# A change to a kernel

A Trainium2 kernel in raw Bass for eight cores. Each change is traced through the code before it is run; then its result is given, and at the end why.

## The inputs

From the reference program:

~~~python
D_MODEL = 1024
BATCH = 16
SEQ = 2048
DEPTH = 2
EPS = 1e-6
POOL_WINDOWS = (2, 4, 8, 16)
POOL_GROUPS = 4
POOL_DH = D_MODEL // 8
POOL_WIDTH = POOL_GROUPS * POOL_DH
CONV_WIDTH = D_MODEL // 2
CONV_K = 3
AB_IN = POOL_WIDTH + 3 * CONV_WIDTH
AB_OUT = POOL_WIDTH + CONV_WIDTH
SGU_CHUNK = 128
SGU_GROUPS = 4
SGU_DH = D_MODEL // 8
SGU_WIDTH = SGU_GROUPS * SGU_DH
SB_HEADS = 8
SB_DH = 64
SB_WIDTH = SB_HEADS * SB_DH
SB_BLOCK = 128
CD_IN = 2 * SGU_WIDTH + 3 * SB_WIDTH
CD_OUT = SGU_WIDTH + SB_WIDTH
D_FF = 4 * D_MODEL
N_AB = (DEPTH + 1) // 2
N_CD = DEPTH // 2
kernel_name = 'hybrid_pool_conv_sgu_stickbreak_trunk'
def setup_inputs(seed: int = 0) -> dict:
    key = jax.random.key(seed)
    ks = jax.random.split(key, 20)
    nrm = jax.random.normal
    f32 = jnp.float32
    res_scale = 1.0 / math.sqrt(2 * DEPTH)
    return {
        'x': nrm(ks[0], (BATCH, SEQ, D_MODEL), f32),
        'mix_norm_g': 1.0 + 0.01 * nrm(ks[1], (DEPTH, D_MODEL), f32),
        'mlp_norm_g': 1.0 + 0.01 * nrm(ks[2], (DEPTH, D_MODEL), f32),
        'ab_w_in': nrm(ks[3], (N_AB, D_MODEL, AB_IN), f32) * D_MODEL ** -0.5,
        'pool_w': nrm(ks[4], (N_AB, POOL_GROUPS, POOL_DH, POOL_DH), f32) * POOL_DH ** -0.5,
        'pool_scale': 1.0 + 0.02 * nrm(ks[5], (N_AB, POOL_GROUPS, POOL_DH), f32),
        'conv_w': nrm(ks[6], (N_AB, CONV_K, CONV_WIDTH), f32) * CONV_K ** -0.5,
        'conv_b': 0.01 * nrm(ks[7], (N_AB, CONV_WIDTH), f32),
        'ab_w_out': nrm(ks[8], (N_AB, AB_OUT, D_MODEL), f32) * AB_OUT ** -0.5 * res_scale,
        'cd_w_in': nrm(ks[9], (N_CD, D_MODEL, CD_IN), f32) * D_MODEL ** -0.5,
        'sgu_norm_g': 1.0 + 0.01 * nrm(ks[10], (N_CD, SGU_WIDTH), f32),
        'sgu_norm_b': 0.01 * nrm(ks[11], (N_CD, SGU_WIDTH), f32),
        'sgu_w': nrm(ks[12], (N_CD, SGU_GROUPS, SGU_CHUNK, SGU_CHUNK), f32) * SGU_CHUNK ** -0.5,
        'sgu_b': 1.0 + 0.01 * nrm(ks[13], (N_CD, SGU_GROUPS, SGU_CHUNK), f32),
        'cd_w_out': nrm(ks[14], (N_CD, CD_OUT, D_MODEL), f32) * CD_OUT ** -0.5 * res_scale,
        'mlp_w1': nrm(ks[15], (DEPTH, D_MODEL, D_FF), f32) * D_MODEL ** -0.5,
        'mlp_w2': nrm(ks[16], (DEPTH, D_FF, D_MODEL), f32) * D_FF ** -0.5 * res_scale,
        'final_norm_g': 1.0 + 0.01 * nrm(ks[17], (D_MODEL,), f32),
    }
~~~

## The kernel

This version passes the check below. Parts that the changes do not touch are left out, as marked.

~~~python
import contextlib
import numpy as np
import concourse.bass as bass
import concourse.mybir as mybir
from concourse.bass_utils import run_bass_kernel_spmd
F32 = mybir.dt.float32
BF16 = mybir.dt.bfloat16
AF = mybir.ActivationFunctionType
ALU = mybir.AluOpType
NCORES = 8
SEQ = 2048
D = 1024
NSEQ = 2
EPS = 1e-6
RING = 16
HT = 1024
NT = 2
NST = 10
NW = 2
NWT = 8
NB1 = 108
NB2 = 72
NBLK = NB1 + NB2
NCF = 128
ZB = (0, 1, 2)
NRMB = (3, 4)
DB = (5, 6, 7)
MIXW = 0.35
AVLAG = 10
def _blk(W, col0):
    return np.ascontiguousarray(
        W[:, col0:col0 + 128].reshape(8, 128, 128).transpose(1, 0, 2)).reshape(128, 1024)
def _mov(W, col0):
    m = np.ascontiguousarray(
        W[:, col0:col0 + 512].reshape(8, 128, 512).transpose(1, 0, 2)).reshape(128, 4, 1024)
    return [np.ascontiguousarray(m[:, i]) for i in range(4)]
def _mlp_blocks(inp, l):
    w1 = inp["mlp_w1"][l]
    w2 = inp["mlp_w2"][l]
    out = []
    for p in range(2):
        for j in range(16):
            out.append(_blk(w1, (p * 16 + j) * 128))
        for c in range(8):
            for q in range(2):
                r0 = p * 2048 + q * 1024
                out.append(_blk(w2[r0:r0 + 1024], c * 128))
    return out
def _prep_weights(inp):
# ... lines 50 to 73 left out
    def col8(v):
        return v.reshape(8, 128).T
# ... lines 76 to 90 left out
    cg = np.concatenate([
        np.tile(inp["sgu_norm_g"][0].reshape(1, 512), (128, 1)),
        np.tile(inp["sgu_norm_b"][0].reshape(1, 512), (128, 1)),
        np.tile(inp["sgu_b"][0].reshape(1, 512), (128, 1)),
# ... lines 95 to 101 left out
    tril = np.tile((j <= k).astype(np.float32), (1, 4))
    sg = np.concatenate([wT, tril], axis=1).astype(np.float32)
    return dict(wblk=wblk, cf=cf, cb=cb, sg=sg, cg=cg)
class Port:
    def __init__(self, eng, sem):
        self.eng = eng
        self.sem = sem
        self.seen = {}
    def wait_ge(self, name, v):
        if v > self.seen.get(name, 0):
            self.eng.wait_ge(self.sem[name], v)
            self.seen[name] = v
class Plan:
    def __init__(self):
# ... lines 116 to 119 left out
        self.pend = []
        self.blk_next = self.blk_use = self.blk_done = 0
        self.bank_rr = 0
        self.bank_out = [None] * 3
        self.nst = self.nfree = self.nsq = self.nrm = self.nvb = 0
        self.st_end = [[] for _ in range(NST)]
        self.vb_end = [0] * 4
        self.sq_end = [0] * 4
        self.rm_end = [[], []]
        self.slot_end = [0] * RING
        self.slot_use = [0] * RING
        self.h_in = [[None] * NT for _ in range(8)]
        self.h_out = [[[] for _ in range(NT)] for _ in range(8)]
        self.xn_v = [[("xn", 0)] * 8 for _ in range(NT)]
        self.xn_mm = [0] * NT
        self.xn_st = [None] * NT
        self.xn_out = [[None] * 8 for _ in range(NT)]
        self.hid_out = [[None] * 8 for _ in range(NT)]
        self.cg_end = []
        self.mix_v = [[None] * 16 for _ in range(NT)]
        self.mix_mm = [0] * NT
        self.mix_cs = [0] * NT
        self.mixer_pl = 0
        self.q_v = [[0] * NT for _ in range(4)]
        self.k_v = [[0] * 4 for _ in range(4)]
        self.V_v = [0] * 16
        self.hsp_v = {}
        self.md = {}
        self.unit = 0
        self.qslot = 3
        self.q_end = [0] * 4
        self.w_end = [0] * NWT
        self.w_own = [None] * NWT
    def up(self, name, by=1):
        self.n[name] = self.n.get(name, 0) + by
        return self.n[name]
    def now(self, name):
        return self.n.get(name, 0)
    def put(self, k, **f):
        f["k"] = k
        self.steps.append(f)
        return f
    def later(self, d, fn, key=None):
        self.pend.append((self.tick + d, self.seq, key, fn))
        self.seq += 1
    def _go(self, item):
        self.pend.remove(item)
        item[3]()
    def step(self):
        self.tick += 1
        while True:
            due = [p for p in self.pend if p[0] <= self.tick]
            if not due:
                break
            self._go(min(due, key=lambda p: p[:2]))
    def need(self, key):
        while any(p[2] == key for p in self.pend):
            self._go(min(self.pend, key=lambda p: p[:2]))
    def prefetch(self, upto=None, after=None):
        while self.blk_next < min(self.blk_done + RING, len(self.blk_seq)) and (upto is None or self.blk_next < upto):
            gb = self.blk_next
            if gb == 2:
                self.put("ldcb", after=after)
            slot = gb % RING
            self.slot_use[slot] = self.up(("ring", slot), 16)
            self.put("ldw", slot=slot, b=self.blk_seq[gb], after=after, mm=self.slot_end[slot])
            self.blk_next += 1
    def take(self, n):
        if self.blk_use + n > self.blk_next:
            self.need("ldw")
        gb = self.blk_use
        self.blk_use += n
        assert self.blk_use <= self.blk_next, (self.blk_use, self.blk_next, self.blk_done)
        return [((gb + i) % RING, self.slot_use[(gb + i) % RING]) for i in range(n)]
    def release(self, n=1):
        def go():
            self.blk_done += n
            self.prefetch()
        self.later(2, go, "ldw")
    def open_bank(self):
        b = self.bank_rr
        self.bank_rr = (b + 1) % 3
        return dict(bank=DB[b], free=self.bank_out[b], slot_b=b)
    def dense(self, k, by, of, t, slots, bank=None, half=None, **f):
        b = bank or self.open_bank()
        mm = self.now("mm") + 1 if half == 0 else self.up("mm")
        for sl, _ in slots:
            self.slot_end[sl] = mm
        need = None
        if of == "xn":
            need = list(self.xn_v[t])
            self.xn_mm[t] = mm
        elif of == "mix":
            need = self.mix_v[t][8:16] if half == 1 else self.mix_v[t][0:8]
            self.mix_mm[t] = mm
        g = self.put(k, bank=b["bank"], free=b["free"], of=of, t=t, slots=slots, need=need, mm=mm, half=half, **f)
        if half != 0:
            g["ev"] = self.up(by)
            self.bank_out[b["slot_b"]] = (by, g["ev"])
        return g
    def stile(self):
        i = self.nst
        self.nst = (i + 1) % NST
        return i
    def rtile(self):
        i = self.nfree
        self.nfree = (i + 1) % 3
        return 7 + i
    def setup(self):
        self.put("ones")
        self.up("cst", 1 + NW)
        for c in range(8):
            self.load_x(0, 0, c, 0, ("sp", "act")[c % 2])
            if c == 1:
                self.put("ldcf")
        for gb in range(RING):
            self.prefetch(gb + 1, after=5 if gb < 2 else 7)
        for c in range(8):
            self.load_x(0, 0, c, 1, "sp", wring=5)
        self.put("ldsg")
    def load_cg(self):
        self.up("cg", 16)
        self.put("ldcg", diff=2 * self.unit)
    def setup_late(self):
        self.load_cg()
        self.put("wmt")
        self.wmt_v = self.up("pl")
    def load_x(self, s, f, c, t, eng="sp", wring=None):
        self.h_in[c][t] = (("h", c, t), self.up(("h", c, t), 16))
        self.put("ldx", s=s, f=f, c=c, t=t, eng=eng, wring=wring, out=self.h_out[c][t])
        self.h_out[c][t] = []
    def load_h(self, s, f, c, t):
        self.h_in[c][t] = (("h", c, t), self.up(("h", c, t), 16))
        self.put("ldh", s=s, f=f, c=c, t=t, out=self.h_out[c][t], hs=self.hsp_v[s, f, c, t])
        self.h_out[c][t] = []
    def spill_h(self, s, f, c, t):
        v = self.up(("hs", c, t), 16)
        self.hsp_v[s, f, c, t] = v
        dev = self.h_in[c][t]
        self.later(3, lambda: self.put("sph", s=s, f=f, c=c, t=t, dev=dev), ("ld", c, t))
        self.h_out[c][t] = self.h_out[c][t] + [(("hs", c, t), v)]
    def load_next(self, nxt, c, t):
        if nxt is None:
            return
        kind, s, f = nxt
        if kind == 1:
            self.load_x(s, f, c, t, "act")
        else:
            self.load_h(s, f, c, t)
    def load_mix(self, s, f, t):
        self.later(4, lambda: self._load_mix(s, f, t), ("mx", t))
    def _load_mix(self, s, f, t):
        v = self.up(("mx", t), 16)
        self.put("ldm", s=s, f=f, t=t, mm=self.mix_mm[t], cs=self.mix_cs[t], md=[self.md[s, f, c, t] for c in (0, 4, 5, 6, 7)])
        self.mix_v[t][0:8] = [(("mx", t), v)] * 8
    def store_xn(self, t):
        v = self.up(("xs", t), 16)
        xn = self.xn_v[t][7]
        self.later(3, lambda: self.put("stx", t=t, xn=xn))
        self.xn_st[t] = (("xs", t), v)
    def load_xn(self, t):
        v = self.up(("xl", t), 16)
        self.put("ldn", t=t, mm=self.xn_mm[t], xs=self.xn_st[t])
        self.xn_v[t] = [(("xl", t), v)] * 8
    def norm_sum(self, c, t, d=1, lag=2):
# ... lines 285 to 287 left out
        m = self.nrm % 2
        self.need(("ld", c, t))
        def square():
            i = self.nsq % 4
# ... lines 292 to 294 left out
            sq = self.up("sq")
            self.put("square", c=c, t=t, i=i, h=self.h_in[c][t], one=one0)
            def summ():
                one = self.up("one")
                self.put("sum", c=c, i=i, sq=sq, m=m, free=self.rm_end[m])
                if c == 7:
                    self.put("rms", m=m, one=one, ln=self.up("ln"))
                    self.rms_v = self.up("rms")
                    self.rms_m = m
            self.later(lag, summ, key)
        self.later(d, square, key)
    def norm_apply(self, t, gcol, final=None, nxt=None, every=2, spill=False):
        self.need(("sum", t))
        rms, m = self.rms_v, self.rms_m
        ends = []
        self.rm_end[m] = ends
        def apply(k):
            g = gcol + k
            if final is None:
                v = ("xn", self.up("xn"))
                xs = [e for e in (self.xn_st[t], self.xn_out[t][k]) if e]
                self.put("apply", c=k, t=t, g=g, m=m, rms=rms, mm=self.xn_mm[t], xs=xs)
                self.xn_v[t][k] = v
                self.h_out[k][t] = self.h_out[k][t] + [v]
            else:
                place = "h" if nxt is None or nxt[0] == 1 else ("xn" if k < 4 else "hid")
                v = ("fin", self.up("fin"))
                e = (("out", k, t), self.up(("out", k, t), 16))
                w = self.put("final", c=k, t=t, g=g, m=m, rms=rms, s=final[0], f=final[1], fin=v[1], place=place,
                             mm=max(self.xn_mm[t], self.mix_mm[t]))
                self.later(2, lambda: self.put("store", c=k, t=t, s=w["s"], f=w["f"], fin=w["fin"], place=place), ("ld", k, t))
                self.h_out[k][t] = self.h_out[k][t] + [e if place == "h" else v]
                if place == "xn":
                    self.xn_out[t][2 * k] = self.xn_out[t][2 * k + 1] = e
                elif place == "hid":
                    self.hid_out[t][2 * k - 8] = self.hid_out[t][2 * k - 7] = e
            if k == 7:
                ends.append(v)
                if spill:
                    self.store_xn(t)
            late = 9 + k // every if final is not None and place == "h" else 3
            self.later(late, lambda: self.load_next(nxt, k, t), ("ld", k, t))
        for k in range(8):
            self.later(1 + k // every, (lambda k: (lambda: apply(k)))(k), ("xn", t))
    def out_proj(self, before=None, after=None, order=tuple(range(8))):
        slots = self.take(8)
        for t in range(NT):
            if before is not None:
                before(t)
            self.need(("mx", t))
            for c in range(8):
                self.need(("ld", c, t))
                g = self.dense("res", "dev", "mix", t, [slots[c]], c=c, order=order, h=self.h_in[c][t])
                self.h_in[c][t] = ("dev", g["ev"])
# ... lines 349 to 352 left out
                yield 1
            after(t)
    def mlp(self, gcol, fin, after, reload=False):
        for p in range(2):
            slots = self.take(16)
            for t in range(NT):
                self.need(("xn", t))
                free = self.mix_mm[t]
                cs = self.mix_cs[t]
                for j in range(16):
                    r = self.rtile()
                    by_act = j % 2 == 1
                    g = self.dense("up", "aev", "xn", t, [slots[j]], c=j, r=r, rfree=self.st_end[r], mix=free, cs=cs,
                                   by_act=by_act, pl=self.mixer_pl, ho=self.hid_out[t][j - 8] if j >= 8 else None)
                    self.mix_v[t][j] = v = ("hia", self.up("hia")) if by_act else ("hid", self.up("hid"))
                    self.st_end[r] = [v]
                    self.step()
# ... lines 370 to 372 left out
            if p == 1 and reload:
                self.later(3, lambda: self.load_xn(0))
                self.later(5, lambda: self.load_xn(1))
            slots = self.take(16)
            for t in range(NT):
# ... lines 378 to 390 left out
                if p == 1:
                    after(t)
        for i in range(7):
            self.st_end[i] = [("mm", self.now("mm"))]
    def mixer0(self, s, f):
        slots = self.take(16)
        for t in range(NT):
            self.need(("xn", t))
            head = f == 0 and t == 0
            free = self.mix_mm[t]
# ... lines 401 to 428 left out
                def pooled(a=a, src=src, tmp=tmp, g=g, head=head, vi=vi, pl=pl2, s1=s1, s2=s2, t=t, free=free, cs=cs):
                    pb0 = self.now("pb")
                    pb = self.up("pb", 3 if head else 1)
                    self.put("pooled", a=a, src=src, tmp=tmp, g=g, head=head, vi=vi, pl=pl, pb=pb0, mm=self.vb_end[vi])
                    for x in (a, s1, s2):
                        self.st_end[x] = [("pb", pb), ("pl", pl)]
                    def poolmm():
                        m = self.dense("pm", "aev", "pb", t, [], vi=vi, g=g, pb=pb, mix=free, cs=cs)
                        self.vb_end[vi] = m["mm"]
                        self.mix_v[t][g] = ("aev", m["ev"])
                    self.later(5, poolmm, ("m0", t))
# ... lines 440 to 452 left out
    def d1a(self, s, f, first, nxt, spill):
# ... lines 454 to 464 left out
        yield from self.mixer0(s, f)
        yield from self.out_proj(before=lambda t: self.need(("m0", t)), after=lambda t: self.later(3, lambda: self.norm_apply(t, 8), ("xn", t)),
                                 order=(4, 3, 5, 2, 6, 1, 7, 0))
        def fin(c, t):
            self.norm_sum(c, t)
            self.spill_h(s, f, c, t)
        def after(t):
            self.later(3, lambda: self.norm_apply(t, 16, nxt=nxt, spill=spill), ("xn", t))
            if spill:
                self.load_mix(nxt[1], nxt[2], t)
        yield from self.mlp(8, fin, after)
    def p1(self, s, f, nxt, loaded=False):
        uv = [[0] * 4 for _ in range(NT)]
        vnb_v = [0] * 4
        def sgu(n, st, vi):
            t = n // 4
            g = self.dense("sg", "dev", "vnb", t, [], n=n, st=st, vi=vi, pl=vnb_v[vi], u=max(uv[t]), wmt=self.wmt_v, cg=cg)
            sg = self.up("sg")
            self.vb_end[vi] = g["mm"]
            self.st_end[st] = [("sg", sg)]
            if n % 4 == 3:
                v = self.up(("cs", t), 16)
                self.mix_cs[t] = v
                self.put("stc", s=s, f=f, t=t, sg=sg)
                self.md[s, f, 0, t] = (("cs", t), v)
        def v(slots, n):
# ... lines 491 to 494 left out
            self.nvb += 1
            st0 = self.now("bn")
            self.up("bn", 3)
            pw = self.up("pl")
            self.dense("v", "aev", "xn", t, slots, n=n, st=st, vi=vi, rfree=self.st_end[st], bn=st0, mm0=self.vb_end[vi])
            self.step()
            def norm2():
                vn = self.up("vn")
                p0 = self.now("pl")
                vnb_v[vi] = self.up("pl", 2)
                self.put("norm2", st=st, vi=vi, pw=pw, vn=vn, pl=p0, mm=self.vb_end[vi], cg=cg)
            self.later(1, norm2, "sgu")
            self.later(5, lambda: sgu(n, st, vi), "sgu")
        self.nvt = 0
        cg = self.now("cg")
        slots = self.take(12)
        for t in range(NT):
            if not loaded:
                self.need(("xn", t))
            free = self.mix_mm[t]
            cs = self.mix_cs[t]
            for m in range(4):
                for j in (2 * m, 2 * m + 1):
                    if j < 4:
                        uv[t][j] = self.dense("u", "aev", "xn", t, [slots[j]], c=j, mix=free, cs=cs)["ev"]
                        self.step()
                        if t == 1:
                            self.release()
                    else:
                        a = j - 4
                        self.q_v[a][t] = self.dense("q", "aev", "xn", t, [slots[4 + j]], a=a, ds=self.now(("ds", a, t)))["ev"]
                        self.step()
                    yield 1
# ... lines 528 to 531 left out
        for t in range(NT):
            for a in range(4):
# ... lines 534 to 546 left out
                if t == 0 and a == 3:
                    self.need("sgu")
                    for i in range(3):
                        self.st_end[i] = [("sg", self.now("sg")), ("pl", self.now("pl"))]
                    if nxt[0] == 2:
                        for tt in range(NT):
                            self.load_mix(nxt[1], nxt[2], tt)
                    else:
                        self.later(2, lambda: self.norm_apply(0, 0), ("xn", 0))
        self.release(4)
        if nxt[0] == 1:
            self.later(2, lambda: self.norm_apply(1, 0), ("xn", 1))
    def d2(self, s, f, nxt, then):
        yield from self.out_proj(after=lambda t: self.later(3, lambda: self.norm_apply(t, 24), ("xn", t)))
        def fin(c, t):
            self.norm_sum(c, t)
        def after(t):
            self.later(3, lambda: self.norm_apply(t, 32, final=(s, f), nxt=nxt), ("xn", t))
            if then is not None:
                self.need("att" if t == 1 else "none")
                self.load_mix(then[0], then[1], t)
        yield from self.mlp(24, fin, after, reload=nxt is not None and nxt[0] == 1)
        if nxt is None:
            self.need(("xn", 0))
            self.need(("xn", 1))
    def attention(self, s, f):
        units = []
        for t in range(NT):
            for a in range(4):
                for i in range(4):
                    qb = 8 * f + 4 * t + i
                    for ck in range(qb // 4, -1, -1):
                        units.append(dict(t=t, a=a, i=i, qb=qb, ck=ck, first=ck == qb // 4, last=ck == 0,
                                          w=(qb % 4 + 1) * 128 if ck == qb // 4 else 512))
        gone = (("pl", self.now("pl")), ("sg", self.now("sg")))
        state = dict(chain=dict(u=[], av=None))
        def slot(k):
# ... lines 584 to 588 left out
            if x["first"]:
                L = ck + 1
# ... lines 591 to 594 left out
            qfree = self.q_end[q]
            self.q_end[q] = 2 * (n + 1) + (0 if x["last"] else 2)
            state["chain"]["u"].append(x)
            chain = state["chain"]
            nkb = x["w"] // 128
            self.put("z", qv=self.q_v[a][t], kv=self.k_v[a][ck], **x)
            def scan():
                self.put("scan", qfree=qfree, gone=gone, **x)
            def diff():
                self.put("diff", **x)
            def turn():
                slot = n % NWT
                x["tr"] = self.up(("tr", slot), 16)
                if self.w_end[slot] is None:
                    self.w_own[slot]["av"]()
                self.put("turn", av=self.w_end[slot], **x)
                self.w_end[slot] = None
                self.w_own[slot] = chain
            def av():
                if not chain["u"]:
                    return
                vv = max(self.V_v[0:x["qb"] + 1])
                g = self.dense("av", "aev", "wt", t, [], chain=list(chain["u"]), a=a, qb=x["qb"], i=x["i"], vv=vv)
                self.av_mm = g["mm"]
                for y in chain["u"]:
                    self.w_end[y["n"] % NWT] = g["mm"]
                if x["i"] == 3:
                    v = self.up(("ds", a, t), 16)
                    self.put("std", s=s, f=f, a=a, t=t, aev=g["ev"])
                    self.md[s, f, 4 + a, t] = (("ds", a, t), v)
                chain["u"] = []
            self.later(1, scan, "att")
            self.later(2, diff, "att")
            self.later(3, turn, "att")
            if k == len(units) - 1 and (s, f) != (1, 1):
                self.later(5, self.load_cg, "att")
            if x["last"]:
                chain["av"] = av
                self.later(AVLAG, av, "att")
                state["chain"] = dict(u=[], av=None)
            assert nkb
        return len(units), slot
    def make(self):
        A, B = 0, 1
        one, two = list(range(NB1)), list(range(NB1, NBLK))
        self.blk_seq = one + one + one[:88] + two + one[88:] + one + two * 3
        self.av_mm = 0
        self.setup()
        def window(gens, total, att):
            n, done, k = 0, 0, 0
            if att is not None:
                n, slot = self.attention(*att)
            for gen in gens:
                for w in gen:
                    done += w
                    while k < n and k < n * done / total:
                        slot(k)
                        k += 1
            assert k == n, (k, n, done)
            self.need("att")
        d1w, d2w = 32 * MIXW + 144, 144
        window([self.d1a(A, 0, True, (1, A, 1), False), self.p1(A, 0, (1, A, 1), False)], 1, None)
        window([self.d1a(A, 1, False, (1, B, 0), False)], d1w - AVLAG - 5, (A, 0))
        window([self.p1(A, 1, (1, B, 0), False)], 1, None)
        window([self.d1a(B, 0, False, (2, A, 0), True), self.d2(A, 0, (1, B, 1), None)], d1w + d2w - AVLAG - 5, (A, 1))
        window([self.p1(B, 0, (1, B, 1), True)], 1, None)
        window([self.d1a(B, 1, False, (2, A, 1), False)], d1w - AVLAG - 5, (B, 0))
        window([self.p1(B, 1, (2, A, 1), False)], 1, None)
        window([self.d2(A, 1, (2, B, 0), (B, 0)), self.d2(B, 0, (2, B, 1), (B, 1))], 2 * d2w - AVLAG - 15, (B, 1))
        window([self.d2(B, 1, None, None)], 1, None)
        while self.pend:
            self._go(min(self.pend, key=lambda p: p[:2]))
        assert self.blk_use == len(self.blk_seq), (self.blk_use, len(self.blk_seq))
        return self
class Builder:
    def __init__(self):
        nc = self.nc = bass.Bass("TRN2", target_bir_lowering=False)
        self.xT = nc.dram_tensor("xT", [NSEQ, D, SEQ], F32, kind="ExternalInput").ap()
        self.wblk = nc.dram_tensor("wblk", [NBLK, 128, 1024], F32, kind="ExternalInput").ap()
        self.cf_d = nc.dram_tensor("cf", [128, NCF], F32, kind="ExternalInput").ap()
        self.cb_d = nc.dram_tensor("cb", [128, 1024], F32, kind="ExternalInput").ap()
        self.sg_d = nc.dram_tensor("sg", [128, 1024], F32, kind="ExternalInput").ap()
        self.cg_d = nc.dram_tensor("cg", [128, 1536], F32, kind="ExternalInput").ap()
        self.oT = nc.dram_tensor("oT", [NSEQ, D, SEQ], F32, kind="ExternalOutput").ap()
        self.hsp = nc.dram_tensor("hsp", [NSEQ, 2, 128, 8, HT], F32, kind="Internal").ap()
        self.mixd = nc.dram_tensor("mixd", [NSEQ, 2, 128, 8, HT], BF16, kind="Internal").ap()
        self.xnd = nc.dram_tensor("xnd", [128, 8, HT], BF16, kind="Internal").ap()
        self.off = 16512
        self.lim = 229344
        self._alloc()
        self.plan = Plan().make()
    def sb(self, name, shape, dt, off=None):
        n = 1
        for s in shape[1:]:
            n *= s
        nbytes = n * (4 if dt == F32 else 2)
        nbytes = (nbytes + 31) // 32 * 32
        if off is None:
            off = self.off
            self.off += nbytes
            assert self.off <= self.lim, (name, self.off)
        return self.nc.alloc_sbuf_tensor_at(name, list(shape), dt, offset=off)
    def _alloc(self):
        nc = self.nc
        sb = self.sb
        self.hT = sb("hT", [128, 8, HT], F32)
        xn_off = self.off
        self.xn = sb("xn", [128, 8, HT], BF16)
        self.xnf = sb("xnf", [128, 8, HT // 2], F32, off=xn_off)
        hid_off = self.off
        self.hid = sb("hid", [128, 16, HT], BF16)
        self.hidf = sb("hidf", [128, 16, HT // 2], F32, off=hid_off)
        self.wring = sb("wring", [128, RING, 1024], BF16)
        kT_off = self.off
        self.kT = sb("kT", [128, 4, SEQ], BF16)
# ... lines 710 to 724 left out
        self.Q = [sb("Q%d" % h, [128, 2049], F32) for h in range(2)]
        self.cg = sb("cgs", [128, 1536], F32, off=q_off)
        self.W = [sb("W%d" % i, [128, 1024], BF16) for i in range(NW)]
        self.WT = [sb("WT%d" % i, [128, 8, 128], BF16) for i in range(NWT)]
        self.sgst = sb("sgst", [128, 1024], F32, off=kT_off)
        ps = [nc.alloc_psum_tensor("ps%d" % i, [128, 1024], F32) for i in range(4)]
        self.bank = [ps[i // 2][:, (i % 2) * 512:(i % 2) * 512 + 512] for i in range(8)]
    def final_tile(self, w):
        c, t = w["c"], w["t"]
        if w["place"] == "h":
            return self.hT[:, c, t * 512:(t + 1) * 512].rearrange("p (a b) -> p a b", a=2)
        if w["place"] == "xn":
            return self.xnf[:, 2 * c:2 * c + 2, t * 256:(t + 1) * 256]
        return self.hidf[:, 2 * c:2 * c + 2, t * 256:(t + 1) * 256]
    def tensor(self, eng, sem):
        P = Port(eng, sem)
        bank, wring, xn, hid = self.bank, self.wring, self.xn, self.hid
        P.wait_ge("cst", 1)
        for w in self.plan.steps:
            k = w["k"]
            if k in ("xb", "gc", "a", "gb", "res", "up", "down", "u", "q", "kk"):
                out = bank[w["bank"]]
                ts = slice(w["t"] * 512, (w["t"] + 1) * 512)
                half = w["half"]
                if w["free"]:
                    P.wait_ge(*w["free"])
                slot, v = w["slots"][0]
                P.wait_ge(("ring", slot), v)
                order = w.get("order", tuple(range(8)))
                src, c0 = (xn, 0) if w["of"] == "xn" else (hid, 8 if half == 1 else 0)
                for i, c in enumerate(order):
                    P.wait_ge(*w["need"][c])
                    ins = eng.matmul(out, lhsT=wring[:, slot, c * 128:(c + 1) * 128], rhs=src[:, c0 + c, ts],
                                     start=(i == 0 and half != 1), stop=(i == 7 and half != 0))
                if half != 0:
                    ins.then_inc(sem["mm"], 1)
            elif k in ("v", "V"):
                out = bank[w["bank"]]
                ns = slice(w["n"] * 128, (w["n"] + 1) * 128)
                if w["free"]:
                    P.wait_ge(*w["free"])
                for c in range(8):
                    slot, v = w["slots"][c // 2]
                    P.wait_ge(("ring", slot), v)
                    P.wait_ge(*w["need"][c])
                    ins = eng.matmul(out, lhsT=xn[:, c, ns], rhs=wring[:, slot, (c % 2) * 512:(c % 2) * 512 + 512],
                                     start=(c == 0), stop=(c == 7))
                ins.then_inc(sem["mm"], 1)
            elif k == "pm":
                P.wait_ge(*w["free"])
                P.wait_ge("pb", w["pb"])
                P.wait_ge("cb", 16)
                g = w["g"]
                eng.matmul(bank[w["bank"]], lhsT=self.cb[:, g * 128:(g + 1) * 128], rhs=self.vb[w["vi"]][:, :],
                           start=True, stop=True).then_inc(sem["mm"], 1)
            elif k == "sg":
                P.wait_ge(*w["free"])
                P.wait_ge("pl", max(w["pl"], w["wmt"]))
                out, vnb = bank[w["bank"]], self.vb[w["vi"]]
                for g in range(4):
                    gs = slice(g * 128, (g + 1) * 128)
                    ins = eng.matmul(out[:, gs], lhsT=vnb[:, gs], rhs=self.wmt[:, gs], start=True, stop=True,
                                     skip_group_check=True)
                ins.then_inc(sem["mm"], 1)
            elif k == "sum":
                c = w["c"]
                if c == 0:
                    for e in w["free"]:
                        P.wait_ge(*e)
                P.wait_ge("sq", w["sq"])
                eng.matmul(bank[NRMB[w["m"]]], lhsT=self.ones[:], rhs=self.sq[w["i"]][:], start=(c == 0), stop=(c == 7),
# ... lines 796 to 808 left out
            elif k == "av":
# ... lines 810 to 812 left out
                for x in chain:
                    P.wait_ge(("tr", x["n"] % NWT), x["tr"])
                for x in chain:
                    nkb = x["w"] // 128
                    for kb in range(nkb):
                        b = x["ck"] * 4 + kb
                        rows = 127 if b == w["qb"] else 128
                        for h in range(2):
                            ins = eng.matmul(out[h * 64:(h + 1) * 64, 0:128],
                                             lhsT=self.V[0:rows, b, a * 128 + h * 64:a * 128 + (h + 1) * 64],
                                             rhs=self.WT[x["n"] % NWT][0:rows, h * nkb + kb, :],
                                             start=(x["first"] and kb == 0), stop=(x["last"] and kb == nkb - 1),
                                             skip_group_check=True)
                ins.then_inc(sem["mm"], 1)
    def scalar(self, eng, sem):
        P = Port(eng, sem)
        bank, st, hid, hT, cf = self.bank, self.st, self.hid, self.hT, self.cf
        def clear(ends):
            for e in ends or ():
                P.wait_ge(*e)
        for w in self.plan.steps:
# ... lines 834 to 953 left out
            elif k == "z":
                for h in range(2):
                    m = 2 * w["n"] + h
                    zb = bank[ZB[m % 3]][:, 0:w["w"]]
                    P.wait_ge("z", m + 1)
                    eng.activation(out=zb, in_=zb, func=AF.Sigmoid, scale=-1.0).then_inc(sem["keep"], 1)
    def vector(self, eng, sem):
        P = Port(eng, sem)
        bank, st, hid, cf, hT, st6 = self.bank, self.st, self.hid, self.cf, self.hT, self.st6
        past = self.cb[:, 512:1024]
        def clear(ends):
            for e in ends or ():
                P.wait_ge(*e)
        for w in self.plan.steps:
# ... lines 968 to 992 left out
            elif k == "pooled":
# ... lines 994 to 1003 left out
                if w["head"]:
                    P.wait_ge("pb", v + 1)
                    eng.tensor_tensor(out=pb[:, 0:16], in0=tmp[:, 0:16], in1=a[:, 16:32],
                                      op=ALU.subtract).then_inc(sem["pb"], 1)
            elif k == "gb":
                i, t = w["i"], w["t"]
                P.wait_ge("mm", max(w["mm"], w["mix"]))
# ... lines 1011 to 1014 left out
            elif k == "res" or (k == "down" and w["half"] == 1):
# ... lines 1016 to 1018 left out
                eng.tensor_tensor(out=h, in0=bank[w["bank"]], in1=h, op=ALU.add).then_inc(sem["dev"], 1)
            elif k == "up" and not w["by_act"]:
                r, t = st[w["r"]], w["t"]
                P.wait_ge("mm", w["mix"])
# ... lines 1023 to 1071 left out
            elif k == "scan":
# ... lines 1073 to 1077 left out
                for h in range(2):
                    m = 2 * w["n"] + h
                    Q = self.Q[h]
                    P.wait_ge("keep", m + 1)
                    if w["first"]:
                        seen, start = past[:, 512 - width:512], 1.0
                    else:
                        P.wait_ge("scan", m - 1)
                        seen, start = past[:, 0:1].to_broadcast([128, width]), Q[:, q + width:q + width + 1]
                    eng.tensor_tensor_scan(out=Q[:, q:q + width][:, ::-1], data0=bank[ZB[m % 3]][:, 0:width][:, ::-1],
                                           data1=seen[:, ::-1] if w["first"] else seen, initial=start, op0=ALU.mult,
                                           op1=ALU.max).then_inc(sem["scan"], 1)
    def gpsimd(self, eng, sem):
        P = Port(eng, sem)
        st, cf, st6 = self.st, self.cf, self.st6
        def clear(ends):
            for e in ends or ():
                P.wait_ge(*e)
        for w in self.plan.steps:
            k = w["k"]
            if k == "ldcb":
                P.wait_ge(("h", w["after"], 0), 16)
                eng.dma_start(out=self.cb[:], in_=self.cb_d).then_inc(sem["cb"], 16)
            elif k == "ldw":
                if w["after"] is not None:
                    P.wait_ge(("h", w["after"], 0), 16)
                P.wait_ge("mm", w["mm"])
                eng.dma_start(out=self.wring[:, w["slot"], :], in_=self.wblk[w["b"]]).then_inc(sem["ring", w["slot"]], 16)
            elif k == "wmt":
                P.wait_ge("sgst", 16)
                eng.tensor_tensor(out=self.wmt[:], in0=self.sgst[:, 0:512], in1=self.sgst[:, 512:1024],
                                  op=ALU.mult).then_inc(sem["pl"], 1)
            elif k == "halo":
                u, a, i, g = st[w["u"]], st[w["a"]], w["i"], w["g"]
                clear(w["ufree"])
                clear(w["afree"])
                if w["head"]:
                    eng.memset(u[:, 0:2], 0.0).then_inc(sem["pl"], 1)
                    eng.memset(a[:, 0:16], 0.0).then_inc(sem["pl"], 1)
                else:
                    eng.tensor_copy(out=u[:, 0:2], in_=self.hc[:, i, :]).then_inc(sem["pl"], 1)
                    eng.tensor_copy(out=a[:, 0:16], in_=self.hp[:, g, :]).then_inc(sem["pl"], 1)
            elif k == "gc":
                P.wait_ge("dev", w["ev"])
                P.wait_ge("pl", w["pl"] - 1)
                eng.tensor_copy(out=self.hc[:, w["i"], :], in_=st[w["u"]][:, 512:514]).then_inc(sem["pl"], 1)
            elif k == "a":
                a, g, p = st[w["a"]], w["g"], w["pl"]
                clear(w["s1free"])
                clear(w["s2free"])
                P.wait_ge("aev", w["ev"])
                P.wait_ge("pl", p)
                src, d, lo = a, 1, 0
                for j in range(g + 1):
                    dst = st[w["s1"]] if j % 2 == 0 else st[w["s2"]]
                    lo += d
                    if j:
# ... lines 1135 to 1155 left out
            elif k == "diff":
                n, q, width = w["n"], w["q"] * 512, w["w"]
                W = self.W[n % NW]
                wide = width - 1 if w["first"] else width
                if n >= NW:
                    P.wait_ge(("tr", (n - NW) % NWT), 16 * ((n - NW) // NWT + 1))
                else:
                    P.wait_ge("cst", 1 + NW)
                for h in range(2):
                    Q = self.Q[h]
                    P.wait_ge("scan", 2 * n + h + 1)
                    eng.tensor_tensor(out=W[:, h * width:h * width + wide], in0=Q[:, q + 1:q + 1 + wide], in1=Q[:, q:q + wide],
                                      op=ALU.subtract).then_inc(sem["diff"], 1)
    def sync(self, eng, sem):
        P = Port(eng, sem)
        hT = self.hT
        for w in self.plan.steps:
            k = w["k"]
            if k == "ldcf":
                eng.dma_start(out=self.cf[:], in_=self.cf_d).then_inc(sem["cf"], 16)
            elif k == "ldsg":
                eng.dma_start(out=self.sgst[:], in_=self.sg_d).then_inc(sem["sgst"], 16)
            elif k == "ldcg":
                P.wait_ge("diff", w["diff"])
                eng.dma_start(out=self.cg[:], in_=self.cg_d).then_inc(sem["cg"], 16)
            elif k == "ldx" and w["eng"] == "sp":
                c, t = w["c"], w["t"]
                tok = w["f"] * HT + t * 512
                if w["wring"] is not None:
                    P.wait_ge(("ring", w["wring"]), 16)
                for e in w["out"]:
                    P.wait_ge(*e)
                eng.dma_start(out=hT[:, c, t * 512:(t + 1) * 512],
                              in_=self.xT[w["s"], c * 128:(c + 1) * 128, tok:tok + 512]).then_inc(sem["h", c, t], 16)
            elif k == "turn":
                n, width = w["n"], w["w"]
                P.wait_ge("diff", 2 * n + 2)
                P.wait_ge("mm", w["av"])
                eng.dma_start_transpose(out=self.WT[n % NWT][:, 0:2 * width // 128, :],
                                        in_=self.W[n % NW][:, 0:2 * width]).then_inc(sem["tr", n % NWT], 16)
        for c in range(8):
            for t in range(NT):
                P.wait_ge(("out", c, t), self.plan.now(("out", c, t)))
    def build(self):
        nc = self.nc
        names = ["cst", "mm", "one", "z", "aev", "sq", "ln", "rms", "keep", "dev", "hid", "hia", "xn", "fin", "scan", "diff",
                 "cnv", "pb", "bn", "vn", "sg", "pl", "cb", "cf", "cg", "sgst"]
        names += [("ring", i) for i in range(RING)] + [("tr", i) for i in range(NWT)]
        names += [(x, c, t) for x in ("h", "hs", "out") for c in range(8) for t in range(NT)]
        names += [(x, t) for x in ("mx", "cs", "xs", "xl") for t in range(NT)]
        names += [("ds", a, t) for a in range(4) for t in range(NT)]
        with contextlib.ExitStack() as es:
            sem = {n: es.enter_context(nc.semaphore("s_" + "_".join(str(x) for x in (n if isinstance(n, tuple) else (n,)))))
                   for n in names}
            block = es.enter_context(nc.Block())
            block.tensor(lambda e: self.tensor(e, sem))
            block.scalar(lambda e: self.scalar(e, sem))
            block.vector(lambda e: self.vector(e, sem))
            block.gpsimd(lambda e: self.gpsimd(e, sem))
            block.sync(lambda e: self.sync(e, sem))
        return nc
_CACHE = {}
def kernel(**inputs):
    x = np.asarray(inputs["x"], np.float32)
    wts = _prep_weights({k: np.asarray(v, np.float32) for k, v in inputs.items() if k != "x"})
    if "nc" not in _CACHE:
        _CACHE["nc"] = Builder().build()
    nc = _CACHE["nc"]
    in_maps = []
    for c in range(NCORES):
        xs = np.ascontiguousarray(x[c * NSEQ:(c + 1) * NSEQ].transpose(0, 2, 1))
        m = {"xT": xs}
        m.update(wts)
        in_maps.append(m)
    res = run_bass_kernel_spmd(nc, in_maps, core_ids=list(range(NCORES)))
# ... lines 1231 to 1235 left out
~~~

## The check

Each version is built for the chip and then run in the instruction-level simulator with its race detector on. The run must end, and the outputs must be finite and agree with the reference within bounds. A version can fail by a data race, a semaphore race, a deadlock, NaN or inf, wrong values, a read of memory that it has not written, or a refusal by the build. The simulator fills memory that was never written with NaN and refuses most reads of bytes that still belong to an earlier tile. The race detector takes semaphore waits and drains, with what follows from them, as order. Queue order serves between TensorE's matmuls and transposes, except in the row-tile case below; on another engine it does not order a compute instruction's write after an earlier compute instruction's read, whatever the distance. It also counts as data races, when nothing orders them, two engines on one PSUM bank and 32-partition quadrant, reads included; two matmuls from different row tiles of one tiling mode into one bank and quadrant; and two Pool instructions in which different Q7 cores both read or both write the same 16 partitions, the cores being counted from each operand's start partition. A wait on an engine's compute instruction covers its earlier compute instructions. Most reads of SBUF or PSUM bytes last written under another tensor's name are refused, padding included.

## Change 1, to the kernel above

~~~diff
--- before.py
+++ after.py
@@ -144,6 +144,7 @@
         self.k_v = [[0] * 4 for _ in range(4)]
         self.V_v = [0] * 16
         self.hsp_v = {}
+        self.kept = {}
         self.md = {}
         self.unit = 0
         self.qslot = 3
@@ -181,9 +182,18 @@
             if gb == 2:
                 self.put("ldcb", after=after)
             slot = gb % RING
-            self.slot_use[slot] = self.up(("ring", slot), 16)
-            self.put("ldw", slot=slot, b=self.blk_seq[gb], after=after, mm=self.slot_end[slot])
+            self.need(("stw", slot))
+            ring = self.slot_use[slot] = self.up(("ring", slot), 16)
+            b = self.blk_seq[gb]
+            kept = self.kept.get(b)
+            self.put("ldk" if kept else "ldw", slot=slot, b=b, after=after, mm=self.slot_end[slot], kept=kept,
+                     ws=self.now(("ws", slot)))
+            if not kept:
+                self.later(8, lambda: self.keep(b, slot, ring), ("stw", slot))
             self.blk_next += 1
+    def keep(self, b, slot, ring):
+        self.put("stw", b=b, slot=slot, ring=ring)
+        self.kept[b] = (("ws", slot), self.up(("ws", slot), 16))
     def take(self, n):
         if self.blk_use + n > self.blk_next:
             self.need("ldw")
@@ -678,6 +688,7 @@
         self.oT = nc.dram_tensor("oT", [NSEQ, D, SEQ], F32, kind="ExternalOutput").ap()
         self.hsp = nc.dram_tensor("hsp", [NSEQ, 2, 128, 8, HT], F32, kind="Internal").ap()
         self.mixd = nc.dram_tensor("mixd", [NSEQ, 2, 128, 8, HT], BF16, kind="Internal").ap()
+        self.wkeep = nc.dram_tensor("wkeep", [NBLK, 128, 1024], BF16, kind="Internal").ap()
         self.xnd = nc.dram_tensor("xnd", [128, 8, HT], BF16, kind="Internal").ap()
         self.off = 16512
         self.lim = 229344
@@ -1102,6 +1113,7 @@
                 if w["after"] is not None:
                     P.wait_ge(("h", w["after"], 0), 16)
                 P.wait_ge("mm", w["mm"])
+                P.wait_ge(("ws", w["slot"]), w["ws"])
                 eng.dma_start(out=self.wring[:, w["slot"], :], in_=self.wblk[w["b"]]).then_inc(sem["ring", w["slot"]], 16)
             elif k == "wmt":
                 P.wait_ge("sgst", 16)
@@ -1187,6 +1199,14 @@
                     P.wait_ge(*e)
                 eng.dma_start(out=hT[:, c, t * 512:(t + 1) * 512],
                               in_=self.xT[w["s"], c * 128:(c + 1) * 128, tok:tok + 512]).then_inc(sem["h", c, t], 16)
+            elif k == "stw":
+                P.wait_ge(("ring", w["slot"]), w["ring"])
+                eng.dma_start(out=self.wkeep[w["b"]], in_=self.wring[:, w["slot"], :]).then_inc(sem["ws", w["slot"]], 16)
+            elif k == "ldk":
+                P.wait_ge(*w["kept"])
+                P.wait_ge(("ws", w["slot"]), w["ws"])
+                P.wait_ge("mm", w["mm"])
+                eng.dma_start(out=self.wring[:, w["slot"], :], in_=self.wkeep[w["b"]]).then_inc(sem["ring", w["slot"]], 16)
             elif k == "turn":
                 n, width = w["n"], w["w"]
                 P.wait_ge("diff", 2 * n + 2)
@@ -1200,7 +1220,7 @@
         nc = self.nc
         names = ["cst", "mm", "one", "z", "aev", "sq", "ln", "rms", "keep", "dev", "hid", "hia", "xn", "fin", "scan", "diff",
                  "cnv", "pb", "bn", "vn", "sg", "pl", "cb", "cf", "cg", "sgst"]
-        names += [("ring", i) for i in range(RING)] + [("tr", i) for i in range(NWT)]
+        names += [(x, i) for x in ("ring", "ws") for i in range(RING)] + [("tr", i) for i in range(NWT)]
         names += [(x, c, t) for x in ("h", "hs", "out") for c in range(8) for t in range(NT)]
         names += [(x, t) for x in ("mx", "cs", "xs", "xl") for t in range(NT)]
         names += [("ds", a, t) for a in range(4) for t in range(NT)]
~~~

### Trace

1. The hunks, in order.
   - `Plan.__init__`: adds the dict `kept` (block to semaphore value).
   - `prefetch`: flushes key `("stw", slot)`, emits `ldk` or `ldw` with `kept` and `ws`, and for an unkept block schedules `keep` 8 ticks later.
   - `keep`: emits `stw`, raises `("ws", slot)` by 16 and records `kept[b]`.
   - Builder: adds the DRAM tensor `wkeep` [180,128,1024] BF16.
   - `gpsimd` `ldw`: adds one wait on `ws`.
   - `sync`: adds `stw` (ring slot to `wkeep`) and `ldk` (`wkeep` to ring slot).
   - `names`: adds 16 `ws` semaphores.

2. Semaphore budget. The first two name lists hold 26. Ring plus `ws` is 32, `tr` 8, `h/hs/out` 48, `mx/cs/xs/xl` 8, `ds` 8. The total is 130, below the 256 per core. No SBUF is added.

3. Are the operands legal? `stw` and `ldk` move [128,1024] BF16 to BF16 on the SP queue. The Trainium skill ties casting DMAs to GpSimd. The cast from F32 `wblk` stays in `ldw` on Pool, and the new DMAs do not cast. `wkeep[b]` has b from 0 to 179 and NBLK = 180, so it is in bounds.

4. Slot reuse with one block per `prefetch` call. Take block 0, slot 0. `setup` calls `prefetch(gb + 1, ...)`, so each call makes one trip. `ring` = 16, and `keep(0, 0, 16)` is pending for tick 8. `stw` waits ring[0] >= 16 and then reads the slot; `ws[0]` goes to 16.
   The next load of slot 0 is block 16, still `ldw`. It waits `mm` of the last matmul on the slot and `ws[0] >= 16`. Matmul reads and the store's read are both finished before the overwrite.
   At gb 108, b = 0 is kept as `(("ws", 0), 16)`. Its slot is 108 % 16 = 12. `ldk` waits ws[0] >= 16, ws[12] at its current value, and `mm`. The read of `wkeep[0]` follows the completed store.

5. Can the two queues raising `ring[slot]` mix their increments? A later load waits `mm` of a matmul that itself waited for the earlier ring value, so the increments are ordered. `stw`'s own ring wait precedes its ws increment, which the next load waits for. That ordering holds for correctly paired stores.

6. Deadlock? `stw` is emitted after its load. `ldk` waits on a store already emitted, and on a `slot_end` of matmuls already emitted. All new waits point backwards in the one `steps` list that every engine walks, so these waits add no cycle.

7. Can `need(("stw", slot))` re-enter `prefetch` and leave `gb` stale? It runs pending items in order only while that key is pending, and those could include a release's `go`. The key lives 8 ticks. A slot comes back only after 16 further blocks are released. In setup the slots are filled at tick 0, and the first `mixer0` pass over t = 0 comes before later work. The exact ticks of release in `mixer0` and `mlp` lie in left-out lines. No printed trip shows re-entry.

8. Which values does the lambda hold? The line is `self.later(8, lambda: self.keep(b, slot, ring), ("stw", slot))` inside a `while` loop. The key is evaluated at once, but `b`, `slot` and `ring` are locals of the call and are read when the lambda runs. The nearby code binds explicitly where a loop is involved: `(lambda k: (lambda: apply(k)))(k)` and `def pooled(a=a, ...)`.
   With one trip per call this is harmless. With two unkept trips, say b = 56 slot 8 then b = 57 slot 9, both lambdas run `keep(57, 9, ring)`. Block 56 is never kept and block 57 is stored twice.

9. What would follow? Two `stw` steps run on the sync queue with the same `wkeep[57]`. The first waits ring[9]; for the second, `Port.seen` already covers that value, so no wait is emitted. Nothing waits for ws[9] between them. The Trainium skill says that two DMAs on one queue are not ordered and that only the completion semaphore orders them. Both write the same DRAM bytes, so this is a write-write race. The bytes are equal, so values would stay right, and block 56 would merely load again through `ldw`.

10. Does a call with two or more unkept trips occur? The number of trips equals the `n` of the release.
    - u blocks in `p1`: `self.release()`, n = 1. They load gb 104 to 107 one at a time.
    - `self.release(4)` at the end of `p1`: in the first pass it brings `blk_done` to 108 if `d1a` used 88 and `p1` 20, so it loads gb 120 to 123, which are b = 12 to 15. These are kept since the setup stores. No lambda is made.
    - q, k and v releases load gb 108 to 119, which are b = 0 to 11, kept as well.
    - `mixer0`, `out_proj` and `mlp` releases lie in left-out lines.

11. `mlp` narrows this. A down tile uses two weight blocks per c: `_mlp_blocks` appends q = 0 and 1 for each c, and `dense` gives half 0 `self.now("mm") + 1` without raising it. The two halves likely belong to one iteration. The natural release after it is of two blocks. The first p = 0 down pass retires blocks 40 to 55 and prefetches 56 to 71, none of them seen before, so a release of two would meet step 9 there. The count itself is not printed, and separate single releases would make separate calls and separate frames.

12. Other neighbours. `turn` on sync now sits behind `stw` and `ldk` waits, which costs time only. The Trainium skill says a transpose next to ordinary DMAs needs nothing. The final sync waits on `out` are unchanged.

13. Weighing. Slot reuse, `wkeep` read-after-write and semaphore pairing close for single-block prefetches, through `P.wait_ge(*w["kept"])` and the `ws` waits. The one real defect is the late-bound lambda. It harms as soon as one release frees two slots for unkept blocks, which the pairwise structure of the down projection makes likely, though its release line is unseen. The forecast is a data race between two stores to one `wkeep` block, with a pass remaining possible if every such release is of a single block.

Verdict before the run: it fails with a data race (chance of passing: 39 in 100).

### Result

The version failed with a data race.

~~~text
RaceCondition: Single-core race (core 0)
WRITE(wkeep) without proper synchronization with prior op WRITE(wkeep) that updates s_ws_9 to 64, but this WRITE only waited on s_ws_9 >= 48. Both are SDMA packets (numbered per (queue, engine) ring, over the whole run, in the order their producers registered them): prior is packets on HWDGE queue of SP (qSPDynamicHW) engines 0,1,2,3,4,5,6,7,8,9,10,11,12,13,14,15 (#71 on engine 0); current is packets on HWDGE queue of SP (qSPDynamicHW) engines 0,1,2,3,4,5,6,7,8,9,10,11,12,13,14,15 (#72 on engine 0): same ring (engine 0), but no packet from #71 up to (not including) #72 carries DMB or WB, and a [cut]
Prior Instruction I-32803 :  SP DMACopy out=[dt.bfloat16@wkeep_set+7471104:[[1024, 128], [1, 1024]]] in=[dt.bfloat16@wring_48_set+9216:[[16384, 128], [1, 1024]]] queue=qSPDynamicHW mode=Copy oob_is_err=True cce_op=AluOpType.bypass single_packet=False ant_dge_precooked=True  update:S[s_ws_9]+=16
Current Instruction I-32804 :  SP DMACopy out=[dt.bfloat16@wkeep_set+7471104:[[1024, 128], [1, 1024]]] in=[dt.bfloat16@wring_48_set+9216:[[16384, 128], [1, 1024]]] queue=qSPDynamicHW mode=Copy oob_is_err=True cce_op=AluOpType.bypass single_packet=False ant_dge_precooked=True  update:S[s_ws_9]+=16
~~~

## Trying a fix

Steps 8 and 9 found it. Offset 7471104 is 57 x 131072, so both stores write wkeep[57]. Source offset 9216 is slot 9. The current store waited for s_ws_9 >= 48, while the prior one raises it to 64. The message is cut after its packet clause.

~~~diff
--- before.py
+++ after.py
@@ -190,5 +190,5 @@
                      ws=self.now(("ws", slot)))
             if not kept:
-                self.later(8, lambda: self.keep(b, slot, ring), ("stw", slot))
+                self.later(8, lambda b=b, slot=slot, ring=ring: self.keep(b, slot, ring), ("stw", slot))
             self.blk_next += 1
     def keep(self, b, slot, ring):
~~~

Each pending store now keeps its own block, slot and ring count, so blocks 56 and 57 are stored once each and both are kept. Their reloads become ldk on SP, guarded by kept, ws and mm. No count or space grows. A fault in the new ldk pairing or a re-entered prefetch could have been hidden, but the printed waits all point backwards and a slot outlives the 8 ticks, so a pass is expected. Chance of passing: 89 in 100.

The patched version stopped with an error in the simulator.

~~~text
RuntimeError: Attempt to update semaphore #138 s_ring_12 but it's being used by a software dma
~~~

### A second try, on top of the first

The first fault is gone: the race on wkeep[57] no longer shows, and a fault it hid does. The message refuses an update of s_ring_12, which a software DMA uses. Slot 12 is loaded at gb 12, 28, 44, 60, 76 and 92 by ldw on gpsimd. blk_seq starts one + one with NB1 = 108, so gb 108 is b = 0, the first kept block, and 108 % 16 = 12. The change's ldk on sync is a hardware-queue DMA that adds 16 to that same semaphore. Each ring semaphore needs one DMA kind. Every slot has this slip. Issuing ldk from gpsimd cures all 16 and keeps the BF16 reload, the counts and the tensor waits. The ws semaphores are raised only by stw on sync, so they need nothing.

~~~diff
--- before.py
+++ after.py
@@ -1116,4 +1116,9 @@
                 P.wait_ge(("ws", w["slot"]), w["ws"])
                 eng.dma_start(out=self.wring[:, w["slot"], :], in_=self.wblk[w["b"]]).then_inc(sem["ring", w["slot"]], 16)
+            elif k == "ldk":
+                P.wait_ge(*w["kept"])
+                P.wait_ge(("ws", w["slot"]), w["ws"])
+                P.wait_ge("mm", w["mm"])
+                eng.dma_start(out=self.wring[:, w["slot"], :], in_=self.wkeep[w["b"]]).then_inc(sem["ring", w["slot"]], 16)
             elif k == "wmt":
                 P.wait_ge("sgst", 16)
@@ -1203,9 +1208,4 @@
                 P.wait_ge(("ring", w["slot"]), w["ring"])
                 eng.dma_start(out=self.wkeep[w["b"]], in_=self.wring[:, w["slot"], :]).then_inc(sem["ws", w["slot"]], 16)
-            elif k == "ldk":
-                P.wait_ge(*w["kept"])
-                P.wait_ge(("ws", w["slot"]), w["ws"])
-                P.wait_ge("mm", w["mm"])
-                eng.dma_start(out=self.wring[:, w["slot"], :], in_=self.wkeep[w["b"]]).then_inc(sem["ring", w["slot"]], 16)
             elif k == "turn":
                 n, width = w["n"], w["w"]
~~~

Every ring increment now comes from gpsimd, as in the passing kernel, and every ws increment from sync. The load still waits for the kept store, the slot's own store and its last matmul. New is that gpsimd waits on sync at reloads; those stores stand earlier in the step list, so no cycle forms. No count or space grows. The kept path now runs for the first time, which leaves some risk, but a pass is likely. Chance of passing: 88 in 100.

The patched version passed the check.

The run confirms that the two mends together pass the check; the patched version was not run on a chip. The move of `ldk` was never tested without the lambda's defaults. The patch cures both faults and keeps the BF16 reload. It gives up issuing the reloads from sync, so they now stand in gpsimd's queue with its compute. Another place to mend is `prefetch`: a semaphore name for `ldk` apart from `ring`, with the waits in `tensor` changed to match, would leave them on sync.

## Why change 1 failed

Two rules decide the case. A closure reads its variables when it runs, as step 8 has it, and by step 9's rule one queue does not order two DMAs that write the same bytes. Before the change `prefetch` deferred no lambda and no weight was written back to DRAM.

For this pair only the checker objects: both stores copy the same bytes, `kept[57]` stands at 80 after the two, so the next readers wait for both, and the twin, likely block 56, is merely loaded again from `wblk`. The waste is real, wrong data is not (not run on a chip).

The second rule comes from the simulator's own error: a semaphore in use by a software DMA may not be updated by a DMA from a hardware queue. The waits that order the increments do not lift the refusal. Before the change every printed load of the ring was an `ldw` on gpsimd, so one kind of DMA raised each `ring` semaphore. The runs show the refusal in the simulator and nothing of what a chip would do.

The trace in hindsight. The forecast of a data race was right. Step 8 decided it, and step 9 followed it to the two unordered stores. Step 7's "16 further blocks" is loose: the first block that a release of n loads gives its slot back after 17 - n further releases of one block, so 13 for the printed `self.release(4)`. The slots filled in `setup` come back after 1 to 16 releases of one block.

Step 11 guessed a release of two blocks from left-out lines. The result settles that a call made at least two trips ending at block 57. Two is likely, because by step 11 the first down pass prefetches from 56, but the adjacent instructions I-32803 and I-32804 would look the same with three trips.

What the trace missed is the second fault. Step 3 asked of the two queues only whether the operands are legal, and step 5 only whether their increments to `ring[slot]` are ordered. Neither asked whether both kinds of DMA may raise one semaphore, and the first try's run showed that the simulator refuses it. So step 13 is false where it calls the late-bound lambda "the one real defect" and takes the semaphore pairing as closed for single-block prefetches. The patched version issues `ldk` from gpsimd and so never meets that question.

To carry over. When a change defers a lambda from inside a loop, check which loop variables it reads at run time and whether any call makes more than one trip; then check whether the resulting repeated DMAs have a completion wait between them. When a new DMA raises an existing semaphore, check also that it is of the same kind, software or hardware queue, as the DMAs that already raise it.
